# A change to a kernel

A Trainium2 kernel in raw Bass. Each change is traced through the code before it is run; then its result is given, and at the end why.

## The inputs

From the reference program:

~~~python
D_MODEL = 1024
BATCH = 1
SEQ = 512
DEPTH = 2
N_MIXERS = 2
N_A_LAYERS = (DEPTH + 1) // 2
N_B_LAYERS = DEPTH // 2
DIL_CONFIGS = ((128, 1), (512, 4), (2048, 16))
N_GROUPS = len(DIL_CONFIGS)
A_HEADS = 8
A_HEAD_DIM = 128
A_WIDTH = A_HEADS * A_HEAD_DIM
A_QKV_COLS = 3 * N_GROUPS * A_WIDTH
B_HEADS = 8
Q_LORA = 256
KV_LORA = 128
NOPE_DIM = 128
ROPE_DIM = 64
V_DIM = 128
QK_DIM = NOPE_DIM + ROPE_DIM
B_IN_COLS = Q_LORA + KV_LORA + ROPE_DIM
D_FF = 4 * D_MODEL
ROPE_THETA = 10000.0
EPS = 1e-6
Q_BLOCK = 128
NEG_FILL = -1e30
POOL_WINDOWS = (2, 4, 8, 16)
N_POOL_GROUPS = 4
POOL_GROUP_DIM = D_MODEL // 16
POOL_WIDTH = N_POOL_GROUPS * POOL_GROUP_DIM
HEAD_DIM = 64
N_Q_HEADS = D_MODEL // 128
N_KV_HEADS = 2
GROUP = N_Q_HEADS // N_KV_HEADS
Q_WIDTH = N_Q_HEADS * HEAD_DIM
KV_WIDTH = N_KV_HEADS * HEAD_DIM
WINDOW = 128
ROT_DIM = HEAD_DIM // 4
ROPE_THETA_2 = 500000.0
CONV_WIDTH = D_MODEL // 4
CONV_K = 3
N_BRANCHES = 3
FFN_K = 3
ALPHA = (2 * DEPTH) ** 0.25
def setup_inputs(seed=0):
    out = dict(first_inputs(seed))
    for name, value in second_inputs(seed + 1).items():
        if name != "x":
            out[name + "_2"] = value
    return out
def setup_inputs(seed=0):
    import zlib
    import numpy as np
    out = dict(_drawn_inputs(seed))
    spreads = {}
    factors = {'a_q_gain': 6.308,
     'a_k_gain': 5.762,
     'b_q_a_gain': 8.0,
     'b_kv_a_gain': 2.864,
     'b_q_gain': 8.0,
     'b_k_gain': 8.0,
     'pool_scale_2': 2.824,
     'attn_sinks_2': 59.568}
    for name, (base, spread) in spreads.items():
        noise = np.random.default_rng([zlib.crc32(name.encode()), seed]).standard_normal(out[name].shape)
        drawn = base * np.exp(spread * noise) if base else spread * noise
        out[name] = __import__('jax').numpy.asarray(drawn.astype(out[name].dtype))
    for name, factor in factors.items():
        out[name] = (out[name] * factor).astype(out[name].dtype)
    return out
~~~

## The kernel

This version passes the check below. Parts that the changes do not touch are left out, as marked.

~~~python
from contextlib import ExitStack, contextmanager
import numpy as np
import concourse.bass as bass
from concourse import mybir
F32 = mybir.dt.float32
F32R = mybir.dt.float32r
BF16 = mybir.dt.bfloat16
I32 = mybir.dt.int32
ALU = mybir.AluOpType
ACT = mybir.ActivationFunctionType
AX_X = mybir.AxisListType.X
P = 128
S = 512
D = 1024
KT = D // P
SLAB = 1024
SLOTS = 4
FREE = 4
NHF = 3
NSQ = 4
A_HEADS, A_GROUPS = 8, 3
B_HEADS = 8
D_FF = 4096
D_FF2 = ((8 * D // 3 + 127) // 128) * 128
UP_SETS = D_FF2 // P // 2
DEPTH2 = 2
ALPHA = float((2 * 2) ** 0.25)
A_SCALE = 128.0 ** -0.5
B_SCALE = 192.0 ** -0.5
H_SCALE = 64.0 ** -0.5
NEG = -1e30
TWO_PI = 6.283185307179586
ROUND = 12582912.0
C_IDENT, C_ONES, C_TOP, C_BOT, C_MEAN, C_ROT = (P * n for n in range(6))
C_EPS6 = 6 * P
C_EPS5, C_FREQ, C_ISROT, C_NOTROT = (C_EPS6 + n for n in range(1, 5))
N_CONST = C_EPS6 + 6
P_MIX, P_FFN, P_AQK, P_BQA, P_BKVA = 0, 16, 32, 38, 40
P_BQN, P_BQR, P_BKN, P_BKR = 41, 42, 43, 44
N_PAR = 46
L_POOL, L_CONV, L_LN1G, L_LN1B, L_LN2G, L_LN2B, L_SINK = 0, 2, 8, 16, 24, 32, 40
L_TAPS = 48
N_LPAR = L_TAPS + 3 * 4 * UP_SETS
L_MIX = N_LPAR
N_LALL = N_LPAR + 2 * P
A_PAIRS2 = dict(slab=36, group=26, sq=24, qk=24, att=16)
FFN_QUARTER = dict(slab=16, group=4, split=8)
M_PAIRS2 = dict(slab=4, group=20, mp=2, att=16)
H_GATES = dict(slab=16, group=6)
H_PART = dict(slab=24, group=6, split=8, up=4)
H_LAYER = dict(slab=120, group=56, split=4 + 8 + 8 + 2 * UP_SETS + 8, att=16, hl=1, sq=16, pre=2, ln=2, ts=2, up=UP_SETS)
class Pos:
    def __init__(self, n, terms=()):
        self.n, self.terms = n, tuple(terms)
    def __add__(self, k):
        return Pos(self.n + k, self.terms)
    def inside(self, per, i):
        return Pos(self.n, self.terms + ((per, i),)) if per else self
    def times(self, k):
        return Pos(self.n * k, [(per * k, i) for per, i in self.terms])
    def value(self, k=0):
        v = self.n + k
        for per, i in self.terms:
            v = i * per + v
        return v
    def mod(self, m):
        assert all(per % m == 0 for per, _ in self.terms), (m, self.n)
        return self.n % m
    def div(self, m):
        assert all(per % m == 0 for per, _ in self.terms), (m, self.n)
        return Pos(self.n // m, [(per // m, i) for per, i in self.terms])
class Counts:
    NAMES = ("slab", "group", "split", "sq", "qk", "att", "ts", "mp", "hl", "ln", "up", "pre")
    def __init__(self):
        self.at = {name: Pos(0) for name in self.NAMES}
    def take(self, name, k=1):
        at = self.at[name]
        self.at[name] = at + k
        return at
    @contextmanager
    def stage(self, **adds):
        start = dict(self.at)
        yield
        for name in self.NAMES:
            went = self.at[name].n - start[name].n
            assert went in (0, adds.get(name, 0)), (name, went, adds)
            self.at[name] = start[name] + adds.get(name, 0)
    @contextmanager
    def loop(self, eng, runs, adds):
        start = dict(self.at)
        with eng.Fori(0, runs) as i:
            for name in self.NAMES:
                self.at[name] = start[name].inside(adds.get(name, 0), i)
            with self.stage(**adds):
                yield i
        for name in self.NAMES:
            self.at[name] = start[name] + runs * adds.get(name, 0)
def staggered(steps, lags, *pieces):
    for j in range(steps + max(lags)):
        for lag, piece in zip(lags, pieces):
            if 0 <= j - lag < steps:
                piece(j - lag)
def add_waits(eng, sem, pos, k=0):
    if pos.terms or pos.n + k > 0:
        eng.wait_ge(sem, pos.value(k))
def block_program(nc, n_slabs, x_in, weights, consts, tables, masks_a, gains, table_h, layer_in, posn, out):
    with ExitStack() as ctx:
        def sb(name, shape, dt=F32):
            return ctx.enter_context(nc.sbuf_tensor(name, shape, dt))
        def sem(name):
            return ctx.enter_context(nc.semaphore(name))
        XT = sb("XT", [P, KT, S])
        HH = sb("HH", [P, KT, S], F32R)
        HL = sb("HL", [P, KT, S], F32R)
        MH = sb("MH", [P, KT, S], F32R)
        ML = sb("ML", [P, KT, S], F32R)
# ... lines 117 to 119 left out
        cst = sb("cst", [P, N_CONST])
        par = sb("par", [P, N_PAR])
# ... lines 122 to 124 left out
        def tiles(at, n=1):
            return arena[:, at * S:(at + n) * S]
        def tiles3(at, n):
            return tiles(at, n).rearrange("p (n s) -> p n s", s=S)
# ... lines 129 to 134 left out
        rs = tiles3(11, 4)
        xg, t1, t2 = tiles(15), tiles(16), tiles(17)
        hf = tiles3(15, NHF)
# ... lines 138 to 143 left out
        lat = tiles3(24, 4)
        msq = tiles3(28, 4)
# ... lines 146 to 159 left out
        UP = 16 + S
# ... lines 161 to 171 left out
        CP = 2 + S
# ... lines 173 to 180 left out
        ps = ctx.enter_context(nc.psum_tensor("ps", [P, 8, S], F32))
# ... lines 182 to 187 left out
        acc_free = [sem("acc_free0"), sem("acc_free1")]
# ... lines 189 to 195 left out
        lat_sq, lat_sum, lat_rs, lat_read = sem("lat_sq"), sem("lat_sum"), sem("lat_rs"), sem("lat_read")
# ... lines 197 to 205 left out
        def held(eng, sem):
            eng.sem_inc(sem, 1)
        def bank(g, n):
            return ps[:, 4 * g.mod(2) + n, :]
        def flat(g, at, n):
            base = 4 * S * g.mod(2) + at
            return psf[:, base:base + n]
        def score_bank(g, j):
            return ps[:, (4 * (g.mod(2) + j) + (0, 4, 1)[j % 3]) % 8, :]
        def head_scores(g, j, h, w):
            return score_bank(g, j)[:, h * w:(h + 1) * w]
        def wait_set_free(eng, g):
            eng.wait_ge(acc_free[g.mod(2)], g.div(2).times(FREE).value(FREE))
        def wait_taken(eng, g, parts=FREE):
            eng.wait_ge(acc_free[g.mod(2)], g.div(2).times(FREE).value(FREE + parts))
        def wait_used(eng, slab):
            eng.wait_ge(w_used, slab.value(1 + SLOTS))
        @block.sync
        def _(sp):
            sp.dma_start(cst[:, :], consts).then_inc(const_load, 16)
            sp.dma_start(par[:, :], gains).then_inc(const_load, 16)
            for n in range(4):
                sp.dma_start(XT[:, 2 * n:2 * n + 2, :], x_in[:, 2 * n:2 * n + 2, :]).then_inc(x_load[n], 16)
# ... lines 229 to 243 left out
        def _(pool):
            def low_part(n, slab):
                pool.wait_ge(w_hi, slab)
                nc.gpsimd.tensor_tensor(wl[:, n, :], raw[:, n, :], wh[:, n, :], ALU.subtract).then_inc(w_lo, 1)
            with pool.Fori(0, n_slabs // SLOTS) as i:
                for n in range(SLOTS):
                    low_part(n, i * SLOTS + (n + 1))
            for n in range(n_slabs - n_slabs % SLOTS, n_slabs):
                low_part(n % SLOTS, n + 1)
        @block.scalar
        def _(act):
            c = Counts()
            act_f = nc.scalar.activation
            def log_and_exp():
                nc.scalar.preload_act_table_set("natural_log_exp_and_others")
            def high_parts(first, k):
                for j in range(k):
                    s = first + j
                    n = s.mod(SLOTS)
                    act.wait_ge(w_load[n], s.div(SLOTS).times(16).value(16))
                    act.wait_ge(w_used, s.value(1))
                    act_f(wh[:, n, :], raw[:, n, :], ACT.Copy).then_inc(w_hi, 1)
            def set_of(nslab, between=None, at=0):
                g, s = c.take("group"), c.take("slab", nslab)
                if between is not None:
                    high_parts(s + SLOTS, at)
                    between()
                    high_parts(s + (SLOTS + at), nslab - at)
                else:
                    high_parts(s + SLOTS, nslab)
                return g, s + (nslab - 1)
            def write_high(dst, src, s):
                act.wait_ge(split_src, s.value(1))
                act_f(dst, src, ACT.Copy).then_inc(split_hi, 1)
            def squares(n, src_tiles, buf, before):
                for t, src in enumerate(src_tiles):
                    before(t)
                    add_waits(act, sq_used, n, t + 1 - NSQ)
                    act_f(buf[:, (n + t).mod(NSQ), :], src, ACT.Square).then_inc(sq_ready, 1)
            early = []
            def first_squares():
                g = c.at["group"] + (-2)
                n = c.take("sq", 4)
                squares(n, [XT[:, t, :] for t in range(4)], sq, lambda t: wait_taken(act, g, t + 1))
                early.append(n)
            def norm(before=None):
                with c.stage(group=1, sq=8 if before else 4, ts=1, split=8):
# ... lines 291 to 302 left out
                    act_f(rs[:, 0, :], bank(g, 0), ACT.Ln, scale=1.0 / D, bias=cst[:, C_EPS6:C_EPS6 + 1])\
                        .then_inc(acc_free[g.mod(2)], FREE)
                    act.drain()
                    act_f(rs[:, 0, :], rs[:, 0, :], ACT.Exp, scale=-0.5).then_inc(ts_ready, 1)
                    s = c.take("split", KT)
                    for t in range(KT):
                        write_high(HH[:, t, :], hf[:, t % NHF, :], s + t)
            def attend(steps, width, sm_b, pT_b, scale, exps, out_at, ahead=2):
                a = c.take("att", steps)
                g = c.take("group", steps)
                def e(j):
                    exps(j, a + j)
                def copy(j):
                    w = width(j)
                    act.wait_ge(att_t, (a + j).value(1))
                    act_f(pT_b[:, j % 2, 0:w], flat(g + j, 2 * S, w), ACT.Copy).then_inc(att_c, 1)
                def high(j):
                    act.wait_ge(att_o, (a + j).value(1))
                    act_f(out_at(j), flat(g + j, 3 * S + 256, P), ACT.Copy).then_inc(att_h, 1)
                if ahead == 2:
                    staggered(steps, (0, 1, 2), e, copy, high)
                else:
                    staggered(steps, (2, 0, 3), copy, e, high)
            def exp_row(width, sm_b, turns, src, scale):
                def e(j, a):
                    act.wait_ge(att_m, a.value(1))
                    act_f(sm_b[:, j % turns, 0:width], src(j), ACT.Exp, scale=scale, bias=col[:, 2 + j % 2:3 + j % 2],
                          accum_out=col[:, 4 + j % 2:5 + j % 2]).then_inc(att_e, 1)
                return e
            def a_copy_square(tset, between=None):
                g, last = set_of(4, between, 2)
                wait_used(act, last)
                n = c.take("sq", 4)
                for t in range(4):
                    tile = 4 * tset + t
                    act_f(qk[:, tile, :], bank(g, t), ACT.Copy)
                    add_waits(act, sq_used, n, t + 1 - NSQ)
                    act_f(sq[:, (n + t).mod(NSQ), :], bank(g, t), ACT.Square).then_inc(sq_ready, 1)
                return g, n
            def a_rms(g, n, q):
                for t in range(4):
                    act.wait_ge(sq_used, (n + t).value(1))
                    act.wait_ge(qk_done, (q + t).value(1))
                    act_f(rs[:, t, :], bank(g, t), ACT.Ln, scale=1.0 / P, bias=cst[:, C_EPS6:C_EPS6 + 1])\
                        .then_inc(acc_free[g.mod(2)], 1)
                act.drain()
                for t in range(4):
                    act_f(rs[:, t, :], rs[:, t, :], ACT.Exp, scale=-0.5).then_inc(rs_ready, 1)
            def a_pair(pair):
                q = c.take("qk", 12)
# ... lines 353 to 356 left out
                wait_used(act, last)
                act_f(vA[:, :, :], ps[:, 4 * g.mod(2):4 * g.mod(2) + 4, :], ACT.Copy).then_inc(acc_free[g.mod(2)], FREE)
                g, last = set_of(2)
                wait_used(act, last)
                act_f(vB[:, :, :], ps[:, 4 * g.mod(2):4 * g.mod(2) + 4, 0:256], ACT.Copy).then_inc(acc_free[g.mod(2)], FREE)
                attend(8, lambda j: 768, sm, pT, A_SCALE, exp_row(768, sm, 2, lambda j: sm[:, j % 2, :], A_SCALE),
                       lambda j: MH[:, pair * 2 + j // 4, j % 4:S:4])
            def ffn(between):
                def quarter(between=None):
                    for _ in range(2):
# ... lines 367 to 370 left out
                        for t in range(5):
                            if t < 4:
                                if t >= 2:
                                    act.wait_ge(split_src, (s + t).value(-1))
                                else:
                                    add_waits(act, split_src, s, 0)
                                act_f(relu[:, t % 2, :], bank(g, t), ACT.Relu).then_inc(acc_free[g.mod(2)], 1)
                            if t >= 1:
                                write_high(MH[:, base + t - 1, :], hf[:, (t - 1) % NHF, :], s + (t - 1))
                    set_of(4)
                    set_of(4, between, 3)
                with c.loop(act, 3, FFN_QUARTER):
                    quarter()
                with c.stage(**{n: k for n, k in FFN_QUARTER.items()}, sq=4 if between is first_squares else 0):
                    quarter(between)
            def wait_last_groups(eng):
                g = c.at["group"]
                wait_taken(eng, g + (-1))
                wait_taken(eng, g + (-2))
            log_and_exp()
            act.wait_ge(const_load, 32)
            norm(lambda t: act.wait_ge(x_load[t // 2], 16))
            with c.loop(act, 2, A_PAIRS2) as i:
                log_and_exp()
                for half in range(2):
                    a_pair(i * 2 + half)
            set_of(4)
            set_of(4, first_squares, 3)
            norm()
            ffn(first_squares)
            norm()
            g, last = set_of(4)
            wait_used(act, last)
            for t in range(3):
                act_f(msq[:, t, :], bank(g, t), ACT.Square)
            for t in range(2):
                op = act_f(lat[:, t, :], bank(g, t), ACT.Copy)
            op.then_inc(lat_sq, 1)
            for t in (3, 2):
                op = act_f(lat[:, t, :], bank(g, t), ACT.Copy)
            op.then_inc(lat_sq, 1)
            act_f(msq[:, 3, :], bank(g, 3), ACT.Square)
            act.wait_ge(lat_sum, 1)
            act_f(rs[:, 0, :], bank(g, 0), ACT.Ln, scale=1.0 / 256, bias=cst[:, C_EPS6:C_EPS6 + 1])
            act_f(rs[:, 1, :], bank(g, 1), ACT.Ln, scale=1.0 / 128, bias=cst[:, C_EPS6:C_EPS6 + 1])\
                .then_inc(acc_free[g.mod(2)], FREE)
            act.drain()
            for t in range(2):
                act_f(rs[:, t, :], rs[:, t, :], ACT.Exp, scale=-0.5).then_inc(lat_rs, 1)
            s = c.take("split", 3)
            for t in range(3):
                write_high(HH[:, t, :], hf[:, t, :], s + t)
            def m_rms(g, rs_b, m2):
                act.wait_ge(mp_sum, m2)
                for t in range(2):
                    act_f(rs_b[t], bank(g, t), ACT.Ln, scale=1.0 / 192, bias=cst[:, C_EPS6:C_EPS6 + 1])\
                        .then_inc(acc_free[g.mod(2)], 2)
                act.drain()
                for t in range(2):
                    act_f(rs_b[t], rs_b[t], ACT.Exp, scale=-0.5).then_inc(mp_rs, 1)
            act.wait_ge(lat_read, 1)
            with c.loop(act, 2, M_PAIRS2) as i:
                log_and_exp()
                for half in range(2):
                    qm, kn, vM, rs_b = qm2[half], kn2[half], vM2[half], rs2[half]
                    m = c.take("mp")
                    gq, last = set_of(1)
                    wait_used(act, last)
                    for t in range(3):
                        act_f(qm[:, t, :], bank(gq, t), ACT.Copy)
                        op = act_f(msq2[:, t, :], bank(gq, t), ACT.Square)
                    op.then_inc(mp_sq, 1)
                    gk, last = set_of(1)
                    wait_used(act, last)
                    for t in range(2):
                        act_f(kn[:, t, :], bank(gk, t), ACT.Copy)
                        act_f(msq3[:, t, :], bank(gk, t), ACT.Square)
                    act_f(vM[:, :, :], ps[:, 4 * gk.mod(2) + 2:4 * gk.mod(2) + 4, :].rearrange(
                        "p b (t s) -> p (b t) s", s=256), ACT.Copy).then_inc(mp_sq, 1)
                    m_rms(gq, rs_b[0:2], m.times(2).value(1))
                    m_rms(gk, rs_b[2:4], m.times(2).value(2))
                base = c.at["group"]
                attend(16, lambda j: S, smM, pTM, B_SCALE,
                       exp_row(S, smM, 3, lambda j: score_bank(base + j, j), B_SCALE),
# ... lines 455 to 460 left out
            def copy_high(s, first, g):
                for t in range(4):
                    wait_taken(act, g, t + 1)
                    act_f(HH[:, first + t, :], XT[:, first + t, :], ACT.Copy).then_inc(split_hi, 1)
            stream = c.at["split"] + 32
            ffn(lambda: copy_high(stream, 0, c.at["group"] + (-2)))
# ... lines 467 to 471 left out
            def layer_norm(beta):
# ... lines 473 to 479 left out
                act.wait_ge(sq_used, n.value(KT))
                act_f(rsH, bank(g, 0), ACT.Ln, bias=cst[:, C_EPS5:C_EPS5 + 1]).then_inc(acc_free[g.mod(2)], FREE)
                act.drain()
                act_f(rsH, rsH, ACT.Exp, scale=-0.5).then_inc(ts_ready, 1)
                c.take("ts")
                s = c.take("split", KT)
                for t in range(KT):
                    act.wait_ge(split_src, (s + t).value(1))
                    act_f(HH[:, t, :], hfH[:, t % NHF, :], ACT.Identity,
                          bias=lpar[:, beta + t:beta + t + 1]).then_inc(split_hi, 1)
            def up_part(sets, first):
                for k in range(sets):
# ... lines 492 to 508 left out
            with c.loop(act, DEPTH2, H_LAYER) as layer:
# ... lines 510 to 514 left out
                for dst, t in ((u[:, 0, 16:UP], 0), (u[:, 1, 16:UP], 1), (xc[:, 0, :], 2), (xc[:, 1, :], 3)):
                    act_f(dst, bank(g, t), ACT.Copy).then_inc(acc_free[g.mod(2)], 1)
                g, last = set_of(2)
                wait_used(act, last)
                act_f(qh[:, 4, :], bank(g, 0), ACT.Copy).then_inc(kq_ready, 1)
                vps = bank(g, 1).rearrange("p (t s) -> p t s", s=P)
                act_f(vzH[:, 0, :, 0:64], vps[:, :, 0:64], ACT.Copy).then_inc(acc_free[g.mod(2)], 1)
                act_f(vzH[:, 1, :, 64:P], vps[:, :, 64:P], ACT.Copy).then_inc(acc_free[g.mod(2)], 2)
                g, last = set_of(4)
                wait_used(act, last)
                for t in range(4):
                    act_f(qh[:, t, :], bank(g, t), ACT.Copy).then_inc(kq_ready, 1)
                g, last = set_of(4)
                wait_used(act, last)
                for dst, t in ((gb[:, 0, :], 0), (gb[:, 1, :], 1), (gc[:, 0, :], 2), (gc[:, 1, :], 3)):
                    act_f(dst, bank(g, t), ACT.Copy).then_inc(acc_free[g.mod(2)], 1)
                g = c.take("group")
                act.wait_ge(layer_load, hl.times(16).value(16))
                for t in range(2):
                    act.wait_ge(mix_done, hl.times(2).value(t + 1))
                    act_f(pooled[:, t, :], bank(g, t), ACT.Identity, scale=lpar[:, L_POOL + t:L_POOL + t + 1])\
                        .then_inc(acc_free[g.mod(2)], 2)
                log_and_exp()
                def exp_heads(j, a):
                    w = P if j % 4 == 0 else 2 * P
                    act.wait_ge(att_m, a.value(1))
                    b = 8 * (j % 2)
                    act_f(col[:, b + 16 + 4:b + 16 + 6], col[:, b + 16 + 6:b + 16 + 8], ACT.Exp)
                    for h in range(2):
                        op = act_f(smH[:, j % 3, h * w:(h + 1) * w], smH[:, j % 3, h * w:(h + 1) * w], ACT.Exp,
                                   scale=H_SCALE, bias=col[:, b + 16 + h:b + 17 + h],
                                   accum_out=col[:, b + 18 + h:b + 19 + h])
                    op.then_inc(att_e, 1)
# ... lines 548 to 553 left out
                for half in range(2):
                    for b, k in enumerate((1, 2, 1)):
# ... lines 556 to 559 left out
                        for t in range(4):
                            act_f(sg[:, t, :], bank(g, t), ACT.Sigmoid).then_inc(acc_free[g.mod(2)], 1)
                        if half == 1 and b == 2:
                            for t in range(4):
# ... lines 564 to 576 left out
        def _(pe):
            c = Counts()
            mm = nc.tensor.matmul
            def slab_set(nslab, per_slab, body, between=None):
                g, s = c.take("group"), c.take("slab", nslab)
                wait_set_free(pe, g)
                for j in range(nslab):
                    pe.wait_ge(w_lo, (s + j).value(1))
                    slot = (s + j).mod(SLOTS)
                    for k in range(per_slab):
                        last = body(g, slot, k, j * per_slab + k)
                    last.then_inc(w_used, 1)
                    if between is not None and j == (nslab > 2):
                        between()
                return g
            def features(nslab, xh, xl, ready, first=0, n_tiles=4, width=512, per_slab=2, between=None):
                n_k = nslab * per_slab
                def body(g, slot, k, kt):
                    ready(kt)
                    for t in range(n_tiles):
                        at = k * width + t * P
                        for w, x in ((wh, xh), (wh, xl), (wl, xh)):
                            op = mm(bank(g, t), w[:, slot, at:at + P], x[:, first + kt, :],
                                    start=(kt == 0 and w is wh and x is xh), stop=(kt == n_k - 1 and w is wl))
                    return op
                return slab_set(nslab, per_slab, body, between)
            def tokens(nslab, per_slab, width, of_block, between=None):
                n_k = nslab * per_slab
                def body(g, slot, k, kt):
                    for t in range(4):
                        for w, x in ((wh, HH), (wl, HH), (wh, HL)):
                            op = mm(bank(g, t)[:, 0:width], of_block(x, kt, t), w[:, slot, k * width:(k + 1) * width],
                                    start=(kt == 0 and w is wh and x is HH), stop=(kt == n_k - 1 and x is HL))
                    return op
                return slab_set(nslab, per_slab, body, between)
            def split_ready(s):
                return lambda kt: pe.wait_ge(split_done, (s + kt).value(1))
            nothing = lambda kt: None
            def keep_clock(g, k):
                for _ in range(k):
                    mm(bank(g, 3), ones, cst[:, 0:S], start=True, stop=True)
            def sum_squares(g, weight, buf, added=False):
                n = c.take("sq", KT)
                if added:
                    pe.wait_ge(pre_ready, c.take("pre").value(1))
                    mm(bank(g, 0), weight, buf[:, n.mod(NSQ), :], start=True, stop=False).then_inc(sq_used, 4)
                for t in range(4 if added else 0, KT):
                    pe.wait_ge(sq_ready, (n + t).value(1))
                    mm(bank(g, 0), weight, buf[:, (n + t).mod(NSQ), :], start=(t == 0), stop=(t == KT - 1))\
                        .then_inc(sq_used, 1)
                keep_clock(g, 2)
            def norm(added=True):
                with c.stage(group=1, sq=8, ts=1, split=8, pre=int(added)):
                    g = c.take("group")
                    wait_set_free(pe, g)
                    sum_squares(g, ones, sq, added)
                    return c.take("split", KT)
            def attend(steps, scores, blocks, values, sm_b, pT_b, ahead=2, skip=0):
                a, g = c.take("att", steps), c.at["group"] + skip
                def score(j):
                    if j < 2:
                        wait_set_free(pe, g + j)
                    scores(j, g + j).then_inc(att_s, 1)
                def last_output_read(j):
                    if j >= 2:
                        wait_set_free(pe, g + j)
                def transpose(j):
                    if blocks(j) > 4:
                        last_output_read(j)
                    pe.wait_ge(att_n, (a + j).value(1))
                    for b in range(blocks(j)):
                        op = nc.tensor.transpose(flat(g + j, 2 * S + b * P, P), sm_b[:, j % ahead, b * P:(b + 1) * P], ident)
                    op.then_inc(att_t, 1)
                def output(j):
                    pe.wait_ge(att_c, (a + j).value(1))
                    if blocks(j) <= 4:
                        last_output_read(j)
                    for b in range(blocks(j)):
                        op = mm(flat(g + j, 3 * S + 256, P), values(j, b), pT_b[:, j % 2, b * P:(b + 1) * P],
                                start=(b == 0), stop=(b == blocks(j) - 1))
                    op.then_inc(att_o, 1)
                def rest():
                    c.take("group", steps)
                    staggered(steps, (0, ahead - 1, ahead), lambda j: score(j) if j else None, transpose, output)
                return lambda: score(0), rest
            def wait_last_groups():
                g = c.at["group"]
                wait_taken(pe, g + (-1))
                wait_taken(pe, g + (-2))
            def a_sums(g, n):
                for t in range(4):
                    pe.wait_ge(sq_ready, (n + t).value(1))
                    mm(bank(g, t), ones, sq[:, (n + t).mod(NSQ), :], start=True, stop=True).then_inc(sq_used, 1)
            def a_pair(ready):
# ... lines 671 to 675 left out
                def scores(j, g):
                    hd, r = j // 4, slice((j % 4) * P, (j % 4 + 1) * P)
                    q3, k3 = 3 * hd, 6 + 3 * hd
                    if j % 4 == 0:
                        pe.wait_ge(qk_done, q.value(4 + (12 if hd else 9)))
                    mm(flat(g, 0, S), qk[:, q3, r], qk[:, k3, :], start=True, stop=True)
                    mm(flat(g, S, P), qk[:, q3 + 1, r], qk[:, k3 + 1, r], start=True, stop=True)
                    return mm(flat(g, S + P, P), qk[:, q3 + 2, r], qk[:, k3 + 2, r], start=True, stop=True)
                def values(j, b):
                    hd, r = j // 4, j % 4
                    if b < 4:
                        return vB[:, b, hd * P:(hd + 1) * P]
                    at = (b - 4) * 256 + hd * P
                    return vA[:, r, at:at + P]
                first, rest = attend(8, scores, lambda j: 6, values, sm, pT, skip=1)
                tokens(2, 4, 256, lambda x, kt, t: x[:, kt, t * P:(t + 1) * P], first)
                rest()
            def ffn(s1):
                with c.loop(pe, 4, FFN_QUARTER):
                    s = c.take("split", 8)
                    features(4, HH, HL, split_ready(s1))
                    features(4, HH, HL, nothing)
                    features(4, MH, ML, split_ready(s))
                    features(4, MH, ML, nothing)
            pe.sem_inc(w_used, SLOTS)
            pe.wait_ge(const_load, 32)
            s1 = norm(added=False)
            with c.loop(pe, 2, A_PAIRS2):
                for half in range(2):
                    a_pair(nothing if half else split_ready(s1))
            wait_last_groups()
            features(4, MH, ML, nothing)
            features(4, MH, ML, nothing)
            ffn(norm())
            s1 = norm()
            g = features(4, HH, HL, split_ready(s1))
            pe.wait_ge(lat_sq, 1)
            mm(bank(g, 0), ones, msq[:, 0, :], start=True, stop=False)
            mm(bank(g, 0), ones, msq[:, 1, :], start=False, stop=True)
            mm(bank(g, 1), ones, msq[:, 2, :], start=True, stop=True).then_inc(lat_sum, 1)
            s1 = c.take("split", 3)
            for t in range(3):
                split_ready(s1)(t)
            with c.loop(pe, 2, M_PAIRS2):
                for _ in range(2):
                    m = c.take("mp")
                    gq = features(1, HH, HL, nothing, n_tiles=3, width=384)
                    def body(g, slot, k, kt):
                        for t in range(2):
                            for w, x in ((wh, HH), (wh, HL), (wl, HH)):
                                mm(bank(g, t), w[:, slot, t * P:(t + 1) * P], x[:, 2, :],
                                   start=(w is wh and x is HH), stop=(w is wl))
                        for t in range(4):
                            for w, x in ((wh, HH), (wl, HH), (wh, HL)):
                                op = mm(bank(g, 2 + t // 2)[:, (t % 2) * 256:(t % 2 + 1) * 256],
                                        x[:, 2, t * P:(t + 1) * P], w[:, slot, 256:512],
                                        start=(t % 2 == 0 and w is wh and x is HH),
                                        stop=(t % 2 == 1 and x is HL), skip_group_check=True)
                        return op
                    gk = slab_set(1, 1, body)
                    pe.wait_ge(mp_sq, m.times(2).value(1))
                    mm(bank(gq, 0), ones, msq2[:, 0, :], start=True, stop=False)
                    mm(bank(gq, 0), ones_top, msq2[:, 2, :], start=False, stop=True)
                    mm(bank(gq, 1), ones, msq2[:, 1, :], start=True, stop=False)
                    mm(bank(gq, 1), ones_bot, msq2[:, 2, :], start=False, stop=True).then_inc(mp_sum, 1)
                    pe.wait_ge(mp_sq, m.times(2).value(2))
                    for t in range(2):
                        mm(bank(gk, t), ones, msq3[:, t, :], start=True, stop=False)
                        op = mm(bank(gk, t), ones_top, msq[:, 3, :], start=False, stop=True)
                    op.then_inc(mp_sum, 1)
                def scores(j, g):
                    pair, h, r = j // 8, j // 4 % 2, slice((j % 4) * P, (j % 4 + 1) * P)
                    if j == 8:
                        pe.wait_ge(mp_done, m.value(1))
                    mm(score_bank(g, j), qm2[pair][:, h, r], kn2[pair][:, h, :], start=True, stop=False)
                    return mm(score_bank(g, j), qm2[pair][:, 2, r], kz2[pair][:, h, :], start=False, stop=True)
                def values(j, b):
                    return vM2[j // 8][:, b, (j // 4 % 2) * P:(j // 4 % 2 + 1) * P]
                first, rest = attend(16, scores, lambda j: 4, values, smM, pTM, ahead=3)
                pe.wait_ge(mp_done, m.value(0))
                first()
                rest()
            wait_last_groups()
            features(4, MH, ML, nothing)
            features(4, MH, ML, nothing)
# ... lines 761 to 777 left out
            def up_part(sets, ready):
                s = c.at["split"]
                for k in range(sets):
                    features(4, HH, HL, ready)
                    c.take("split", 2)
                    c.take("up")
                features(sets, MH, ML, split_ready(s))
                features(sets, MH, ML, nothing)
# ... lines 786 to 788 left out
                def rotate(g, first, n):
                    for t in range(n):
                        pe.wait_ge(kq_ready, hl.times(5).value(first + t + 1))
                        mm(bank(g, t), rot_w, qh[:, (first + t + 4) % 5, :], start=True, stop=True).then_inc(rot_done, 1)
                def kv(g, slot, k, kt):
                    for w, x in ((wh, HH), (wh, HL), (wl, HH)):
                        mm(bank(g, 0), w[:, slot, k * 256:k * 256 + P], x[:, kt, :],
                           start=(kt == 0 and w is wh and x is HH), stop=(kt == KT - 1 and w is wl))
                    for t in range(4):
                        for w, x in ((wh, HH), (wl, HH), (wh, HL)):
                            op = mm(bank(g, 1)[:, t * P:(t + 1) * P], x[:, kt, t * P:(t + 1) * P],
                                    w[:, slot, k * 256 + P:(k + 1) * 256],
                                    start=(kt == 0 and t == 0 and w is wh and x is HH),
                                    stop=(kt == KT - 1 and x is HL), skip_group_check=True)
                    return op
# ... lines 804 to 813 left out
                def scores(j, g):
                    t, n = j // 4, j % 4
                    keys = slice(0, P) if n == 0 else slice((n - 1) * P, (n + 1) * P)
                    w = P if n == 0 else 2 * P
                    for h in range(2):
                        op = mm(head_scores(g, j, h, w), qh[:, t, n * P:(n + 1) * P], kzH[:, h, keys],
                                start=True, stop=True)
                    return op
                def values(j, b):
                    n = j % 4
                    per = 1 if n == 0 else 2
                    return vzH[:, b // per, (n - per + 1) + b % per, :]
# ... lines 826 to 843 left out
        def _(dve):
            c = Counts()
            v = nc.vector
            def split(count, make, buf, dst, own=False):
                s = c.take("split", count)
                add_waits(dve, split_done, s, 0)
                for t in range(count + 1):
                    if t < count:
                        if t >= NHF:
                            dve.wait_ge(split_done, (s + t).value(1 - NHF))
                        make(t, buf[:, t % NHF, :]).then_inc(split_src, 1)
                    if t >= 1:
                        dve.wait_ge(split_hi, (s + t).value(0))
                        h, lo = dst(t - 1)
                        v.tensor_tensor(lo, buf[:, (t - 1) % NHF, :], h, ALU.subtract).then_inc(split_done, 1)
            def parts(H, L, first=0):
                return lambda t: (H[:, first + t, :], L[:, first + t, :])
            def norm(gain):
                with c.stage(group=1, sq=8, ts=1, split=8):
                    ts = c.take("ts")
                    dve.drain()
                    dve.wait_ge(ts_ready, ts.value(1))
                    split(KT, lambda t, tile: v.scalar_tensor_tensor(
                        out=tile, in0=XT[:, t, :], scalar=par[:, gain + t:gain + t + 1], in1=rs[:, 0, :],
                        op0=ALU.mult, op1=ALU.mult), hf, parts(HH, HL))
            def residual(nslab, half, scale=None):
                g, s = c.take("group"), c.take("slab", nslab)
                dve.drain()
                wait_used(dve, s + (nslab - 1))
                for t in range(4):
                    x = XT[:, 4 * half + t, :]
                    if scale is None:
                        op = v.tensor_tensor(x, bank(g, t), x, ALU.add)
                    else:
                        op = v.scalar_tensor_tensor(out=x, in0=x, scalar=scale, in1=bank(g, t), op0=ALU.mult, op1=ALU.add)
                    op.then_inc(acc_free[g.mod(2)], 1)
            def add_four(tiles4, by, dst):
                v.tensor_tensor(dst, tiles4[0], tiles4[1], ALU.add)
                v.tensor_tensor(by, tiles4[2], tiles4[3], ALU.add)
                dve.drain()
                v.tensor_tensor(dst, dst, by, ALU.add).then_inc(pre_ready, 1)
            def add_squares():
                n = c.at["sq"]
                dve.wait_ge(sq_ready, n.value(4))
                assert n.mod(NSQ) == 0
                add_four([sq[:, t, :] for t in range(4)], sq[:, 2, :], sq[:, 0, :])
            def add_stream():
                dve.drain()
                add_four([XT[:, t, :] for t in range(4)], t2H, t1H)
            def skip_set(nslab):
                s = c.take("slab", nslab)
                return c.take("group"), s + (nslab - 1)
            def low_part(a, g, j, out_at):
                dve.wait_ge(att_h, (a + j).value(1))
                h, lo = out_at(j)
                v.tensor_tensor(lo, flat(g + j, 3 * S + 256, P), h, ALU.subtract)\
                    .then_inc(acc_free[(g + j).mod(2)], FREE)
            def attend(steps, reduce, normalise, out_at, lags=None, beside=lambda j: None):
                a, g = c.take("att", steps), c.take("group", steps)
                def low(j):
                    low_part(a, g, j, out_at)
                def top(j):
                    dve.wait_ge(att_s, (a + j).value(1))
                    held(dve, dve_held)
                    reduce(j, g + j)
                def bottom(j):
                    dve.wait_ge(att_e, (a + j).value(1))
                    normalise(j).then_inc(att_n, 1)
                def softmax(j):
                    top(j)
                    bottom(j)
                if lags is None:
                    staggered(steps, (0, 2), softmax, low)
                else:
                    staggered(steps, (lags[0],) + lags, top, beside, bottom, low)
            def normalise_row(width, sm_b, turns):
                def f(j):
                    v.reciprocal(col[:, 6 + j % 2:7 + j % 2], col[:, 4 + j % 2:5 + j % 2])
                    dve.drain()
                    return v.tensor_scalar(sm_b[:, j % turns, 0:width], sm_b[:, j % turns, 0:width],
                                           col[:, 6 + j % 2:7 + j % 2], None, ALU.mult)
                return f
            def negate(j, scale):
                dve.drain()
                v.tensor_scalar(col[:, 2 + j % 2:3 + j % 2], col[:, j % 2:j % 2 + 1], -scale, None, ALU.mult)\
                    .then_inc(att_m, 1)
# ... lines 930 to 953 left out
                def reduce(j, g):
                    v.tensor_tensor_reduce(out=sm[:, j % 2, :], in0=flat(g, 0, 768),
                                           in1=mask_a[:, (j % 4) * 768:(j % 4 + 1) * 768], scale=1.0, scalar=NEG,
                                           op0=ALU.add, op1=ALU.max, accum_out=col[:, j % 2:j % 2 + 1])
                    negate(j, A_SCALE)
                attend(8, reduce, normalise_row(768, sm, 2),
                       lambda j: (MH[:, pair * 2 + j // 4, j % 4:S:4], ML[:, pair * 2 + j // 4, j % 4:S:4]))
            def ffn(after_first):
                def quarter(between=None):
                    for half in range(2):
                        g, _ = skip_set(4)
                        def make(t, tile):
                            wait_taken(dve, g, t + 1)
                            return v.tensor_tensor(tile, relu[:, t % 2, :], relu[:, t % 2, :], ALU.mult)
                        split(4, make, hf, parts(MH, ML, 4 * half))
                    residual(4, 0)
                    if between is not None:
                        between()
                    residual(4, 1)
                with c.loop(dve, 3, FFN_QUARTER):
                    quarter()
                with c.stage(**FFN_QUARTER):
                    quarter(after_first)
            for n in range(2):
                dve.sem_inc(acc_free[n], FREE)
            dve.sem_inc(qk_done, 4)
            dve.wait_ge(const_load, 32)
            for n in range(4):
                dve.wait_ge(x_load[n], 16)
            norm(P_MIX)
            dve.wait_ge(table_load, 32)
            with c.loop(dve, 2, A_PAIRS2) as i:
                for half in range(2):
                    a_pair(i * 2 + half)
            residual(4, 0)
            add_squares()
            residual(4, 1)
            norm(P_FFN)
            ffn(add_squares)
            norm(P_MIX + 8)
            skip_set(4)
            def swap32(dst, src, b):
                v.tensor_tensor(dst[b:b + 32, :], src[b + 32:b + 64, :], tab[b + 32:b + 64, 3, :], ALU.mult)
                v.tensor_tensor(dst[b + 32:b + 64, :], src[b:b + 32, :], tab[b:b + 32, 3, :], ALU.mult)
            dve.wait_ge(lat_sq, 2)
            v.tensor_scalar(xg, lat[:, 3, :], par[:, P_BKR:P_BKR + 1], None, ALU.mult).then_inc(lat_read, 1)
            dve.drain()
            v.tensor_tensor(t1, xg, tab[:, 2, :], ALU.mult)
            swap32(t2, xg, 0)
            swap32(t2, xg, 64)
            dve.drain()
            v.tensor_tensor(kR, t1, t2, ALU.add)
            dve.drain()
            dve.wait_ge(lat_rs, 2)
            gains3 = (P_BQA, P_BQA + 1, P_BKVA)
            split(3, lambda t, tile: v.scalar_tensor_tensor(
                out=tile, in0=lat[:, t, :], scalar=par[:, gains3[t]:gains3[t] + 1], in1=rs[:, t // 2, :],
                op0=ALU.mult, op1=ALU.mult), hf, parts(HH, HL))
            for kz in kz2:
                v.memset(kz[64:P, 0, :], 0.0)
                v.memset(kz[0:64, 1, :], 0.0)
            def m_norm(n, m, pair):
                qm, kn, kz, rs_b = qm2[pair], kn2[pair], kz2[pair], rs2[pair]
                if n == 0:
                    dve.wait_ge(mp_rs, m.times(4).value(2))
                    for h in range(2):
                        v.scalar_tensor_tensor(out=qm[:, h, :], in0=qm[:, h, :], scalar=par[:, P_BQN:P_BQN + 1],
                                               in1=rs_b[h], op0=ALU.mult, op1=ALU.mult)
                if n == 1:
                    for h in range(2):
                        r = slice(64 * h, 64 * h + 64)
                        v.scalar_tensor_tensor(out=xg[r, :], in0=qm[r, 2, :], scalar=par[r, P_BQR:P_BQR + 1],
                                               in1=rs_b[h][r, :], op0=ALU.mult, op1=ALU.mult)
                    dve.drain()
                if n == 2:
                    v.tensor_tensor(t1, xg, tab[:, 2, :], ALU.mult)
                    swap32(t2, xg, 0)
                if n == 3:
                    swap32(t2, xg, 64)
                    dve.drain()
                if n == 4:
                    v.tensor_tensor(qm[:, 2, :], t1, t2, ALU.add)
                    dve.wait_ge(mp_rs, m.times(4).value(4))
                if n in (4, 5):
                    v.scalar_tensor_tensor(out=kn[:, n - 4, :], in0=kn[:, n - 4, :], scalar=par[:, P_BKN:P_BKN + 1],
                                           in1=rs_b[n - 2], op0=ALU.mult, op1=ALU.mult)
                if n == 6:
                    for h in range(2):
                        r = slice(64 * h, 64 * h + 64)
                        op = v.tensor_tensor(kz[r, h, :], kR[r, :], rs_b[2 + h][r, :], ALU.mult)
                    op.then_inc(mp_done, 1)
            with c.loop(dve, 2, M_PAIRS2) as i:
                m0, m1 = c.take("mp"), c.take("mp")
                c.take("group", 4)
# ... lines 1048 to 1050 left out
                def reduce(j, g):
                    v.tensor_reduce(col[:, j % 2:j % 2 + 1], score_bank(g, j), AX_X, ALU.max)
                    negate(j, B_SCALE)
                def out_at(j):
                    at = slice((j % 4) * P, (j % 4 + 1) * P)
                    return MH[:, i * 4 + j // 4, at], ML[:, i * 4 + j // 4, at]
# ... lines 1057 to 1088 left out
            def copy_low(s, first):
                for t in range(4):
                    dve.wait_ge(split_hi, (s + t).value(first + 1))
                    v.tensor_tensor(HL[:, first + t, :], XT[:, first + t, :], HH[:, first + t, :], ALU.subtract)\
                        .then_inc(split_done, 1)
# ... lines 1094 to 1101 left out
            def layer_norm(gamma, beta, after):
# ... lines 1103 to 1106 left out
                for t in range(KT):
                    v.tensor_tensor(XT[:, t, :], XT[:, t, :], bank(g, 0), ALU.subtract).then_inc(ln_x, 1)
                dve.drain().then_inc(acc_free[g.mod(2)], FREE)
                dve.wait_ge(ts_ready, ts.value(1))
                s = c.take("split", KT)
# ... lines 1112 to 1127 left out
            def up_part(sets, first, last=False):
                for k in range(sets):
# ... lines 1130 to 1132 left out
                    def tap(w, t):
                        at = L_TAPS + w * 4 * UP_SETS + 4 * k + t
                        return lpar[:, bass.ds(first + at, 1)]
                    for w in (1, 0):
                        for t in range(4):
# ... lines 1138 to 1142 left out
                            if not w:
                                op.then_inc(acc_free[g.mod(2)], 1)
                        dve.drain()
                    def make(t, tile):
                        dve.wait_ge(silu_ready, n.times(2).value(t + 1))
                        return v.tensor_tensor(tile, silu[:, t, :], ycv[:, yb + 2 + t, :], ALU.mult)
# ... lines 1149 to 1153 left out
            with c.loop(dve, DEPTH2, H_LAYER):
# ... lines 1155 to 1179 left out
                for n, t in enumerate((4, 0, 1, 2, 3)):
                    g = gq if t < 4 else gkv
                    dve.wait_ge(rot_done, hl.times(5).value(n + 1))
                    v.tensor_tensor(t1H, qh[:, t, :], cosH, ALU.mult)
                    v.tensor_tensor(t2H, bank(g, t % 4), sinH, ALU.mult).then_inc(acc_free[g.mod(2)], 1)
                    dve.drain()
                    if t < 4:
# ... lines 1187 to 1219 left out
                def out_at(j):
                    at = slice((j % 4) * P, (j % 4 + 1) * P)
                    return MH[:, 2 + j // 4, at], ML[:, 2 + j // 4, at]
# ... lines 1223 to 1232 left out
                def mixed(t, tile):
                    wait_taken(dve, gp, 2 * t + 2)
                    return v.tensor_copy(tile, pooled[:, t, :])
# ... lines 1236 to 1252 left out
                def merged_low(s, first):
                    for t in range(first, first + 4):
                        dve.wait_ge(split_hi, (s + t).value(1))
                        v.tensor_tensor(HL[:, t, :], mg[:, t, :], HH[:, t, :], ALU.subtract).then_inc(split_done, 1)
# ... lines 1257 to 1293 left out
def slabs(w, width):
    k, n = w.shape
    kt, per = k // P, SLAB // width
    w = w.reshape(kt // per if kt >= per else 1, min(kt, per), P, n // width, width)
    w = w.transpose(3, 0, 2, 1, 4).reshape(-1, P, min(kt, per) * width)
    out = np.zeros((w.shape[0], P, SLAB), w.dtype)
    out[:, :, :w.shape[2]] = w
    return out
# ... lines 1302 to 1311 left out
    def ffn(layer):
        for q in range(4):
            out.append(slabs(a["ffn_w1"][layer][:, q * 1024:(q + 1) * 1024], 512))
            out.append(slabs(a["ffn_w2"][layer][q * 1024:(q + 1) * 1024, :], 512))
# ... lines 1316 to 1371 left out
    def rope(d):
        freqs = 10000.0 ** (-np.arange(0, d, 2, dtype=f) / f(d))
        angle = (np.arange(S, dtype=f)[:, None] * freqs.astype(f)[None, :]).T
        cos, sin = np.cos(angle), np.sin(angle)
        return np.concatenate([cos, cos]), np.concatenate([sin, -sin])
# ... lines 1377 to 1426 left out
def kernel(**inputs):
# ... lines 1428 to 1431 left out
    cst, tables, mask, table_h = constants()
# ... lines 1433 to 1444 left out
    args = [nc.dram_tensor(name, v.shape, mybir.dt.from_np(v.dtype), kind="ExternalInput").ap()
            for name, v in arrays.items()]
    out = nc.dram_tensor("out", (P, KT, S), F32, kind="ExternalOutput").ap()
# ... lines 1448 to 1452 left out
~~~

## The check

Each version is built for the chip and then run in the instruction-level simulator with its race detector on. The run must end, and the outputs must be finite and agree with the reference within bounds. A version can fail by a data race, a semaphore race, a deadlock, NaN or inf, wrong values, a read of memory that it has not written, or a refusal by the build. The simulator fills memory that was never written with NaN and refuses most reads of bytes that still belong to an earlier tile.

## Change 1, to the kernel above

~~~diff
--- before.py
+++ after.py
@@ -407,15 +407,13 @@
                 op = act_f(lat[:, t, :], bank(g, t), ACT.Copy)
             op.then_inc(lat_sq, 1)
             for t in (3, 2):
-                op = act_f(lat[:, t, :], bank(g, t), ACT.Copy)
-            op.then_inc(lat_sq, 1)
-            act_f(msq[:, 3, :], bank(g, 3), ACT.Square)
+                act_f(lat[:, t, :], bank(g, t), ACT.Copy)
+            act_f(msq[:, 3, :], bank(g, 3), ACT.Square).then_inc(lat_sq, 1)
             act.wait_ge(lat_sum, 1)
-            act_f(rs[:, 0, :], bank(g, 0), ACT.Ln, scale=1.0 / 256, bias=cst[:, C_EPS6:C_EPS6 + 1])
-            act_f(rs[:, 1, :], bank(g, 1), ACT.Ln, scale=1.0 / 128, bias=cst[:, C_EPS6:C_EPS6 + 1])\
-                .then_inc(acc_free[g.mod(2)], FREE)
-            act.drain()
-            for t in range(2):
+            for t, width in enumerate((256, 128)):
+                act_f(rs[:, t, :], bank(g, t), ACT.Ln, scale=1.0 / width, bias=cst[:, C_EPS6:C_EPS6 + 1])\
+                    .then_inc(acc_free[g.mod(2)], 2)
+                act.drain()
                 act_f(rs[:, t, :], rs[:, t, :], ACT.Exp, scale=-0.5).then_inc(lat_rs, 1)
             s = c.take("split", 3)
             for t in range(3):
@@ -713,14 +711,15 @@
             mm(bank(g, 0), ones, msq[:, 0, :], start=True, stop=False)
             mm(bank(g, 0), ones, msq[:, 1, :], start=False, stop=True)
             mm(bank(g, 1), ones, msq[:, 2, :], start=True, stop=True).then_inc(lat_sum, 1)
+            pe.wait_ge(lat_sq, 2)
+            keep_clock(g, 3)
             s1 = c.take("split", 3)
-            for t in range(3):
-                split_ready(s1)(t)
             with c.loop(pe, 2, M_PAIRS2):
                 for _ in range(2):
                     m = c.take("mp")
-                    gq = features(1, HH, HL, nothing, n_tiles=3, width=384)
+                    gq = features(1, HH, HL, split_ready(s1), n_tiles=3, width=384)
                     def body(g, slot, k, kt):
+                        split_ready(s1)(2)
                         for t in range(2):
                             for w, x in ((wh, HH), (wh, HL), (wl, HH)):
                                 mm(bank(g, t), w[:, slot, t * P:(t + 1) * P], x[:, 2, :],
@@ -1004,11 +1003,12 @@
             dve.drain()
             v.tensor_tensor(kR, t1, t2, ALU.add)
             dve.drain()
-            dve.wait_ge(lat_rs, 2)
             gains3 = (P_BQA, P_BQA + 1, P_BKVA)
-            split(3, lambda t, tile: v.scalar_tensor_tensor(
-                out=tile, in0=lat[:, t, :], scalar=par[:, gains3[t]:gains3[t] + 1], in1=rs[:, t // 2, :],
-                op0=ALU.mult, op1=ALU.mult), hf, parts(HH, HL))
+            def normed(t, tile):
+                dve.wait_ge(lat_rs, 1 + t // 2)
+                return v.scalar_tensor_tensor(out=tile, in0=lat[:, t, :], scalar=par[:, gains3[t]:gains3[t] + 1],
+                                              in1=rs[:, t // 2, :], op0=ALU.mult, op1=ALU.mult)
+            split(3, normed, hf, parts(HH, HL))
             for kz in kz2:
                 v.memset(kz[64:P, 0, :], 0.0)
                 v.memset(kz[0:64, 1, :], 0.0)
~~~

### Trace

1. Hunks in order.
- ACT, latent block: the second `lat_sq` increment moves from the copy of `lat[:, 2]` to the Square into `msq[:, 3]`. The two Ln/Exp passes become a loop over banks 0 and 1, with `acc_free` raised by 2 twice and `lat_rs` by 1 after each Exp.
- PE: adds `pe.wait_ge(lat_sq, 2)` and `keep_clock(g, 3)`, which writes `bank(g, 3)`. The three `split_done` waits before the pair loop move into `features` (kt 0 and 1) and into the `gk` body (tile 2).
- DVE: the single `lat_rs` wait of 2 becomes `1 + t // 2` inside `normed`. `hf`, `lat`, `rs`, `HH` and `HL` are touched as before.

2. `lat_sq`. ACT raises it to 1 at the copy of `lat[:, 1]`, after the Squares of banks 0 to 2 into `msq[:, 0..2]`. It then copies banks 3 and 2 and squares bank 3, and that Square raises it to 2. ScalarE's queue is strict FIFO by the Trainium skill's PSUM page, and an increment attached to an engine instruction fires on its completion. DVE's `dve.wait_ge(lat_sq, 2)` precedes its read of `lat[:, 3]`; that copy is earlier in the same FIFO as the new incrementing instruction, so the wait covers at least what it did. Only ACT raises the semaphore, so no other increment can meet either wait.

3. Can the new PE wait close a cycle? PE waits on `lat_sq` 2 after issuing the three matmuls whose last one raises `lat_sum`. ACT issues the Square of bank 3 before `act.wait_ge(lat_sum, 1)`. So neither wait needs what lies behind the other, and PE gets 2 whether or not ACT has passed `lat_sum`.

4. `keep_clock(g, 3)` issues `mm(bank(g, 3), ones, cst[:, 0:S], start=True, stop=True)` three times. `cst` has 774 columns and `const_load` 32 was awaited by PE at its start; 512 fp32 columns fill one bank. `g` there is the value returned by `features`. Who still reads bank 3? ACT's copy into `lat[:, 3]` and its Square into `msq[:, 3]`, and the Square carries the awaited increment. The old increment, on the copy of bank 2, would not have covered that Square; the moved one does. While the three matmuls run, ACT may be on Ln of bank 0 or 1 or still at its waits, so PE and ACT are on different banks.

5. Could the set be given away while `keep_clock` is running? ACT frees set g by 2 + 2 = FREE. The next group with g's parity is g + 2, which is `gk` of the first half, and its first access is PE's own matmuls, behind `keep_clock` in the PE queue. The skill says that MATMULs start and complete in program order. Nobody reads bank 3 of the set before `gk` overwrites it with `start` set on its first 256 columns; the later block of that bank finds cleared bits and overwrites as well. The dummy values therefore never reach a result.

6. Freeing by halves: the first Ln adds 2 after bank 0, the second adds 2 after bank 1. `wait_set_free` asks for the full FREE multiple, so PE cannot pass on the first 2. DVE takes this set with `skip_set(4)` and adds nothing here. Bank 1 is the last bank read by ACT, and banks 2 and 3 were read earlier in the FIFO. The total is 4, as before.

7. RMS values. Trip t=0: Ln with 1/256 on bank 0, drain, Exp in place on `rs[:, 0]`, `lat_rs` = 1. Trip t=1: Ln with 1/128 on bank 1, drain, Exp on `rs[:, 1]`, `lat_rs` = 2. The read-after-write on `rs` has a drain in each trip. Scales and epsilon match the removed lines.

8. DVE: `normed` waits for 1, 1, 2 at t = 0, 1, 2 and reads `rs[:, 0]`, `rs[:, 0]`, `rs[:, 1]`. Each index is produced by that count. ACT writing `rs[:, 1]` beside DVE reading `rs[:, 0]` touches separate tiles. `hf[0..2]` are arena tiles 15, 16, 17, the same bytes as `xg`, `t1`, `t2`; the kept `dve.drain()` after the `kR` add separates their last read from the new writes. ACT's Exp waits for nothing from `split`, so waiting for 2 in the middle of `split` cannot block.

9. Moved `split_done` waits. `s1` is taken outside the pair loop, after earlier loops have restored plain counts, so `value` has no loop term. First trip: `features` with `nslab=1, per_slab=2` calls `ready(0)` and `ready(1)`, waiting s1+1 and s1+2 before reading `HH/HL` 0 and 1. The `gk` body waits s1+3 before reading index 2. DVE raises `split_done` on each low part after waiting for ACT's `split_hi`, so both HH and HL of that index are written. Later halves and the second trip repeat satisfied waits; `M_PAIRS2` has no split count.

10. The removed early wait had a side effect: ACT's first `qm` and `msq2` writes came after all three low parts. Now `wait_used` for `gq` proves only low parts 0 and 1. What can DVE still be doing? ACT's own `write_high` for t=2 waits `split_src` s+3, so DVE has finished reading `lat[:, 2]` and `rs[:, 1]`. What remains of `split` is the low part of index 2, reading `hf[2]` (tile 17) and `HH[2]`, and writing `HL[2]`.

11. Might `qm`, `kn`, `msq2`, `msq3` or `rs_b` share tile 17? Their definitions are left out. `m_norm` uses tile 17 as `t2` while `qm` and `kn` of that pair are live, so those cannot share it. `msq2` is written before `mp_sq` is raised and is not placed by a printed line; this stays a small residue. `msq3`, `vM` and `rs_b` follow `gk`, whose body waits s1+3, so they are ordered after the last low part.

12. Old latent tiles: `msq[:, 0..2]` were read by PE before `lat_sum`, which ACT awaited; `lat[:, 3]` was released by `lat_read`; `lat[:, 0..2]` by `split_src`. Any reuse of these by ACT in the loop stays ordered. `msq[:, 3]` is written before `lat_sq` 2, ahead of PE's later `ones_top` read.

13. Progress on PE: `gq` needs set g+1, freed by the preceding norm's ACT Ln; its slabs are split by ACT's `set_of(4)` before the latent copies. DVE needs only ACT for `normed` and its low parts. No wait depends on PE entering the loop.

14. Weighing: no wrong count, lost producer or cycle was found. The riskiest new access is the dummy write into `bank(g, 3)`, closed by `act_f(msq[:, 3, :], bank(g, 3), ACT.Square).then_inc(lat_sq, 1)` with `pe.wait_ge(lat_sq, 2)`. The unseen placement of `msq2` against tile 17 is the only remaining doubt. The forecast is a pass.

Verdict before the run: it passes the check (chance of passing: 90 in 100).

### Result

The version passed the check.

## Why change 1 passed

A near version failed with a data race:

~~~text
PsumBankConflict: PSUM bank conflict (core 0): PE WRITE(ps) and the earlier Activation READ(ps) both use PSUM bank 7, partitions 0-31, and nothing orders them: the earlier instruction is Activation instruction #574 and engine PE is only synchronized with Activation instructions through #573.
Prior Instruction I-1264 : ACT Activation out=[dt.float32@arena_set+15872:[[22016, 128], [1, 512]]] in=[dt.float32@ps_set+3584:[[4096, 128], [1, 512]], 0, 1, 0] func=ActivationFunctionType.Square 
[cut]
~~~

From that version to this one:

~~~diff
--- before.py
+++ after.py
@@ -408,7 +408,6 @@
             op.then_inc(lat_sq, 1)
             for t in (3, 2):
-                op = act_f(lat[:, t, :], bank(g, t), ACT.Copy)
-            op.then_inc(lat_sq, 1)
-            act_f(msq[:, 3, :], bank(g, 3), ACT.Square)
+                act_f(lat[:, t, :], bank(g, t), ACT.Copy)
+            act_f(msq[:, 3, :], bank(g, 3), ACT.Square).then_inc(lat_sq, 1)
             act.wait_ge(lat_sum, 1)
             for t, width in enumerate((256, 128)):
~~~

The riskiest place is the added `keep_clock(g, 3)`, whose matmuls write `bank(g, 3)` while ACT may still be reading that bank. ACT reads it twice: the copy into `lat[:, 3]`, then `act_f(msq[:, 3, :], bank(g, 3), ACT.Square)`. PE passes `pe.wait_ge(lat_sq, 2)` first, and here the second increment sits on that Square, the last read of bank 3 in ACT's queue. `acc_free` cannot protect it, because PE writes into the set without waiting for ACT to free it.

In the near version the increment sat one instruction earlier, on the copy of bank 2. The message says PE was synchronized with Activation instructions through #573, while the reader, #574, is a Square from `ps_set+3584`. That is element 3584 = 7 × 512, hence bank 7, which is `bank(g, 3)` for an odd `g`. The differing lines move the increment exactly from #573 to #574.

The rule comes from the message and the PSUM page: a TensorE write and a ScalarE read of one bank and quadrant must be ordered, and an engine-attached increment fires when its own instruction completes. On a chip such an overlap would raise `PSUM_COLLISION` and can return wrong data to the reader (not run).

The trace in hindsight. The forecast was right. Step 4 decided it: it named the Square as the last read of bank 3 and said the old increment would not have covered it, which the near version's message confirms. Step 11 rested on left-out lines for where `msq2` lies; the pass shows that no race was reported there, so that doubt closes for the simulator. Step 13's claim about the preceding norm freeing the other set leans partly on left-out norm lines; the run ended, so no deadlock arose.

To carry over. When a matmul is added that writes a PSUM bank before its set is released, find the last read of that bank on the other engine and, where PE waits directly on an increment of that engine, check that the awaited increment sits on that read or on a later compute instruction or drain of the same in-order queue.
